# A change to a kernel

A Trainium2 kernel in raw Bass. Each change is traced through the code before it is run; then its result is given, and at the end why.

## The inputs

From the reference program:

~~~python
D_MODEL = 1024
BATCH = 1
SEQ = 256
DEPTH = 1
HEAD_DIM = 64
DIL_GROUPS = ((128, 1), (512, 4), (2048, 16))
N_DIL_GROUPS = 3
DIL_HEADS = 4
MOBA_HEADS = 8
MOBA_BLOCK = 256
MOBA_TOPK = 3
MOBA_Q_CHUNK = 16
N_SELF_HEADS = N_DIL_GROUPS * DIL_HEADS + MOBA_HEADS
REL_BUCKETS = 32
REL_MAX_DIST = 2048
N_MEM = 256
CROSS_HEADS = 4
CROSS_HEAD_DIM = 128
PEER_HEADS = 8
PEER_N_KEYS = 128
PEER_N_EXPERTS = PEER_N_KEYS * PEER_N_KEYS
PEER_KEY_DIM = 256
PEER_TOPK = 16
PEER_TOKEN_CHUNK = 128
RMS_EPS = 1e-6
NEG_INF = -1e30
DIL_WIDTH = N_DIL_GROUPS * 3 * DIL_HEADS * HEAD_DIM
MOBA_WIDTH = 3 * MOBA_HEADS * HEAD_DIM
GATE_WIDTH = 2 * D_MODEL
IN_COLS = DIL_WIDTH + MOBA_WIDTH + GATE_WIDTH
kernel_name = 'hybrid_dilated_moba_peer_layer'
_drawn_inputs = setup_inputs
def setup_inputs(seed: int = 0) -> dict:
    key = jax.random.key(seed)
    ks = jax.random.split(key, 20)
    f32 = jnp.float32
    D = D_MODEL
    def nrm(k, shape, scale):
        return jax.random.normal(k, shape, f32) * scale
    def gain(k, shape):
        return 1.0 + 0.05 * jax.random.normal(k, shape, f32)
    wa = DIL_HEADS * HEAD_DIM
    wb = MOBA_HEADS * HEAD_DIM
    wc = CROSS_HEADS * CROSS_HEAD_DIM
    return {
        'x': nrm(ks[0], (BATCH, SEQ, D), 1.0),
        'mem': nrm(ks[1], (BATCH, N_MEM, D), 1.0),
        'rel_bias': nrm(ks[2], (REL_BUCKETS, N_SELF_HEADS), 0.5),
        'g_mix': gain(ks[3], (DEPTH, D)),
        'w_in': nrm(ks[4], (DEPTH, D, IN_COLS), D ** -0.5),
        'b_gate': nrm(ks[5], (DEPTH, GATE_WIDTH), 0.02),
        'w_branch_a': nrm(ks[6], (DEPTH, wa, D), wa ** -0.5),
        'w_branch_b': nrm(ks[7], (DEPTH, wb, D), wb ** -0.5),
        'w_out': nrm(ks[8], (DEPTH, D, D), D ** -0.5),
        'g_cross': gain(ks[9], (DEPTH, D)),
        'g_mem': gain(ks[10], (DEPTH, D)),
        'w_q_cross': nrm(ks[11], (DEPTH, D, wc), D ** -0.5),
        'w_kv_cross': nrm(ks[12], (DEPTH, D, 2 * wc), D ** -0.5),
        'w_o_cross': nrm(ks[13], (DEPTH, wc, D), wc ** -0.5),
        'g_ffn': gain(ks[14], (DEPTH, D)),
        'w_q_peer': nrm(ks[15], (DEPTH, D, PEER_HEADS * PEER_KEY_DIM), D ** -0.5),
        'peer_sub_keys': nrm(ks[16], (DEPTH, 2, PEER_N_KEYS, PEER_KEY_DIM // 2), (PEER_KEY_DIM // 2) ** -0.5),
        'peer_u': nrm(ks[17], (DEPTH, PEER_N_EXPERTS, D), D ** -0.5),
        'peer_v': nrm(ks[18], (DEPTH, PEER_N_EXPERTS, D), 0.5),
        'g_final': gain(ks[19], (D,)),
    }
def setup_inputs(seed=0):
    import zlib
    import numpy as np
    out = dict(_drawn_inputs(seed))
    spreads = {}
    factors = {'b_gate': 5.849, 'g_cross': 2.932}
    for name, (base, spread) in spreads.items():
        noise = np.random.default_rng([zlib.crc32(name.encode()), seed]).standard_normal(out[name].shape)
        drawn = base * np.exp(spread * noise) if base else spread * noise
        out[name] = jnp.asarray(drawn.astype(out[name].dtype))
    for name, factor in factors.items():
        out[name] = (out[name] * factor).astype(out[name].dtype)
    return out
~~~

## The kernel

This version passes the check below. Parts that the changes do not touch are left out, as marked.

~~~python
from contextlib import ExitStack
import numpy as np
import concourse.bass as bass
from concourse import mybir
ALU = mybir.AluOpType
ACT = mybir.ActivationFunctionType
AX = mybir.AxisListType
F32 = mybir.dt.float32
F32R = mybir.dt.float32r
U32 = mybir.dt.uint32
P = 128
D = 1024
S = 256
TILES = S // P
CHUNKS = D // P
HEAD_DIM = 64
DIL_HEADS, DIL_GROUPS = 4, 3
MOBA_HEADS = 8
SELF_HEADS = DIL_HEADS * DIL_GROUPS + MOBA_HEADS
SOFTMAXES = DIL_HEADS + MOBA_HEADS
CROSS_HEADS, CROSS_DIM = 4, 128
PEER_HEADS, PEER_KEYS, TOPK = 8, 128, 16
EPS = 1e-6
MASKED = -1e30
# ... lines 25 to 31 stand in the diff
PANELS = ([f"qkv{j}" for j in range(15)] + [f"gate{j}" for j in range(8)]
          + ["branch_a", "branch_b0", "branch_b1", "kv0", "kv1"] + [f"out{j}" for j in range(4)] + ["kv2", "kv3"]
          + [f"qcross{j}" for j in range(2)] + [f"ocross{j}" for j in range(2)]
          + [f"qpeer{j}" for j in range(PEER_HEADS)])
RAW_RING = 2
SPLIT_RING = 3
RING = 8
GROUP = 2
DIAGS = 4
UNITS = TILES * PEER_HEADS
# ... lines 42 to 48 stand in the diff
QUERIES_FIRST = 3
SPLIT_AT_SLOT = 5
SPLIT_AFTER_GELU = 1
QUERY_AFTER_GROUP = 3
SCORES_AFTER_GROUP = 5
LAST_SPLIT = PANELS.index("qpeer2")
OWN_PLACE = SPLIT_RING
# ... lines 56 to 65 stand in the diff
    for n in range(ALL_FROM + TOPK):
        b = JOINS[n] if n in JOINS else waiting.pop(0)
        waiting.append(b)
        buffers.append(b)
# ... lines 70 to 73 left out
PLACE_OF = {"ocross1": OWN_PLACE, "qpeer0": PANELS.index("qcross0") % SPLIT_RING,
# ... lines 75 to 78 left out
    if PANELS[n] in PLACE_OF:
# ... lines 80 to 85 left out
    before = PANEL_BEFORE.get(name, PANELS[n - SPLIT_RING if n < LAST_SPLIT else n - 1])
# ... lines 87 to 96 left out
GATE_AFTER_TURN = {1: 2, 3: 3, 5: 4, 7: 5, 9: 6, 11: 7}
def product_order():
    order = []
    def add(name, engine):
# ... lines 101 to 110 stand in the diff
        if r in GATE_AFTER_SCORES:
            add(f"gate{GATE_AFTER_SCORES[r]}", "act")
    for r in range(SOFTMAXES + 1):
        if r < SOFTMAXES:
            for s in self_slots(r):
                add(f"probs_t{s}", ("act", "dve")[s % 2])
# ... lines 117 to 146 left out
        for half in range(2):
# ... lines 148 to 168 left out
def taken_count(name):
    return sum(1 for other, _ in PRODUCTS[:PLACE[name] + 1] if TAKER[other] == TAKER[name])
# ... lines 171 to 176 left out
def build(nc, x_in, mem_in, rel_bias, panels, keys_in, experts, gain_cols, gain_rows, ident_in,
          onehot_in, mask_in, iota_in, out):
    with ExitStack() as ctx:
        def sb(name, shape, dt=F32):
            return ctx.enter_context(nc.sbuf_tensor(name, shape, dt))
        def sem(name):
            return ctx.enter_context(nc.semaphore(name))
        line_dram = nc.dram_tensor("line_scratch", [LINE_COPIES, SELF_HEADS, LINE_PAD], F32)
        x = sb("x", [P, TILES, D])
        raw = sb("raw", [P, RAW_RING, PANEL])
# ... lines 187 to 194 left out
        ident = sb("ident", [P, P])
        gains = sb("gains", [P, 48])
        half_b = sb("half_b", [P, 16])
        iota = sb("iota", [P, PAIRS])
        keysT = sb("keysT", [P, 2, PEER_KEYS])
# ... lines 200 to 213 left out
        spare = sb("spare", [P, 1])
# ... lines 215 to 217 left out
        key_rest = sb("key_rest", [P, 2, PEER_KEYS])
        ranked = sb("ranked", [P, 2, 2, TOPK])
        ranked_i = sb("ranked_i", [P, 2, TOPK], U32)
        pairs = sb("pairs", [P, 2, PAIRS])
        pairs_rest = sb("pairs_rest", [P, PAIRS])
        top = sb("top", [P, TOPK])
        top_at = sb("top_at", [P, TOPK], U32)
        top_atf = sb("top_atf", [P, TOPK])
        expert_f = sb("expert_f", [P, TOPK])
        expert = sb("expert", [P, AHEAD, TOPK], U32)
        neg_top = sb("neg_top", [P, 1])
# ... lines 229 to 256 left out
        line = part(18944, LINE_PAD)
        line_mask = part(19328, LINE_PAD)
        onehot = part(19712, LINE_PAD)
        rel_sb = part(20096, SELF_HEADS)
        keys_rows = part(20160, 2, PEER_KEYS)
        mem_rows = part(20480, TILES, D)
        qcT = part(0, CROSS_HEADS, S)
        c_probs = part(1024, CROSS_HEADS, TILES * S)
        c_probsT = part(3072, 2, TILES * S)
        cross_xn = part(5120, TILES, D)
        ckT = part(9216, CROSS_HEADS, S)
        cV = part(10240, TILES, CROSS_HEADS * CROSS_DIM)
        pick = work[:].rearrange("p (k c) -> p k c", k=TOPK)
        ring = part(0, RING, 2 * D)
# ... lines 271 to 277 stand in the diff
        def at_buffer(b):
            return ring[:, b, :] if b < RING else late_ring[:, LATE[b - RING], :]
        def buffer_of(u, s):
            first = isinstance(u, int) and u < QUERY_UNITS
            return BUFFER_OF_SLOT[u * TOPK + s if first else ALL_FROM + s]
        def slot(u, s):
            return at_buffer(buffer_of(u, s))
        last_squares = slot(UNITS - 1, 0)[:, 0:D]
        gained = slot(UNITS - 1, 1)[:, 0:512]
        def landed_count(u, s):
# ... lines 288 to 290 left out
            before = BUFFER_OF_SLOT[:ALL_FROM].count(BUFFER_OF_SLOT[ALL_FROM + s])
            return u * 16 + 16 * (before - QUERY_UNITS + 1)
        def query_rows(h, t):
            return qpT[:, h % 2, :, (1 - t) * P:(2 - t) * P]
        def split_parts(n):
            place = split_place(n)
# ... lines 297 to 306 stand in the diff
        panel_in = [sem(f"panel_in{i}") for i in range(RAW_RING)]
        early_in = {name: sem(f"early_in_{name}") for name in LOADED_EARLY}
        w_hi_ready = sem("w_hi_ready")
        w_lo_ready = sem("w_lo_ready")
# ... lines 311 to 315 left out
        product_ready = sem("product_ready")
        taken = {"act": sem("taken_act"), "dve": sem("taken_dve")}
# ... lines 318 to 342 left out
        h_rows_ready = sem("h_rows_ready")
        route_step = sem("route_step")
        top_ready = sem("top_ready")
# ... lines 346 to 351 stand in the diff
        acts_ready = sem("acts_ready")
        diag_ready = sem("diag_ready")
        final_ready = sem("final_ready")
# ... lines 355 to 369 left out
        SMALL = 5
# ... lines 371 to 376 left out
        def wait_apart(eng, semaphore, value):
            eng.wait_ge(semaphore, value)
            eng.nop(nofuse=True)
        block = ctx.enter_context(nc.Block())
# ... lines 381 to 389 stand in the diff
            sp.dma_start(gains[:], gain_cols).then_inc(first_in, 16)
            load_panel(0)
            load_panel(1)
            sp.dma_start(iota[:], iota_in).then_inc(small_in, 16)
            sp.dma_start(rel_sb[0:rel_bias.shape[0]], rel_bias).then_inc(small_in, 16)
# ... lines 395 to 409 stand in the diff
                if name == "qkv2":
                    sp.wait_ge(taken["dve"], taken_count("line"))
                    sp.dma_start(line_dram.ap().rearrange("q h c -> h q c"),
                                 line[0:SELF_HEADS].unsqueeze(1).to_broadcast([SELF_HEADS, LINE_COPIES, LINE_PAD])
                                 ).then_inc(line_out, 16)
                if name in BIAS_AFTER:
                    a = BIAS_AFTER.index(name)
                    if a == 0:
                        sp.wait_ge(line_out, 16)
# ... lines 419 to 422 left out
                if name == "qcross0":
                    sp.wait_ge(merged_ready, CHUNKS // 2)
                    sp.dma_start(g_ffn_row, gain_rows[0:1].to_broadcast([P, D])).then_inc(rows_in, 16)
            sp.wait_ge(w_lo_ready, PANELS.index("qpeer4") + 1)
            sp.dma_start(g_final_row, gain_rows[1:2].to_broadcast([P, D])).then_inc(final_row_in, 16)
            for n, (t, half) in enumerate(((0, 0), (0, 1), (1, 1))):
                sp.wait_ge(final_ready, n + 1)
                cols = slice(half * 512, (half + 1) * 512)
                sp.dma_start(out[0, t * P:(t + 1) * P, cols], x[:, t, cols]).then_inc(out_done, 16)
            sp.wait_ge(out_done, 16 * 2 * TILES)
        @block.tensor
        def _(pe):
            def begin(name):
                n = PLACE[name]
                if n >= BANKS:
                    before = PRODUCTS[n - BANKS][0]
                    pe.wait_ge(taken[TAKER[before]], taken_count(before))
                return bank(name)
# ... lines 441 to 450 left out
            def turn(stage, xn):
                pe.wait_ge(xn_ready, NORM[stage] + 1)
                for c in range(4):
                    b = begin(f"turn_{stage}{c}")
                    for k in range(2):
                        for t in range(TILES):
                            mm = pe.transpose(b[:, k * S + t * P:k * S + (t + 1) * P],
                                              xn[:, t, (2 * c + k) * P:(2 * c + k + 1) * P], ident[:])
                    mm.then_inc(product_ready, 1)
            def channels_by_tokens(name, acts_t, stage=None):
                w = panel(name)
                b = begin(name)
                for blk in range(2):
                    for k in range(CHUNKS):
# ... lines 465 to 467 left out
                        mm = split_product(b[:, blk * S:(blk + 1) * S], cut(w, slice(None), slice(at, at + P)),
                                           cut(acts_t, slice(None), k, slice(None)), k == 0, k == CHUNKS - 1)
                mm.then_inc(product_ready, 1)
            def tokens_by_channels(name, acts_t):
                w = panel(name)
                b = begin(name)
                for t in range(TILES):
                    for k in range(CHUNKS):
                        mm = split_product(b[:, t * S:(t + 1) * S],
                                           cut(acts_t, slice(None), k, slice(t * P, (t + 1) * P)),
                                           cut(w, slice(None), slice(k * S, (k + 1) * S)), k == 0, k == CHUNKS - 1)
                mm.then_inc(product_ready, 1)
            def all_taken(name):
                for e in ("act", "dve"):
                    count = sum(1 for other, _ in PRODUCTS[:PLACE[name] + 1] if TAKER[other] == e)
                    if count:
                        pe.wait_ge(taken[e], count)
            h_pair = (h_hi, h_lo)
# ... lines 486 to 505 stand in the diff
                    b = begin(f"score{s}")
                    lo = HEAD_DIM * (head % 2)
                    q = qT[lo:lo + HEAD_DIM, head // 2, :]
                    k = kT[lo:lo + HEAD_DIM, head // 2, :]
                    pe.matmul(b[:, 0:P], q[:, 0:P], k[:, 0:P], start=True, stop=True)
                    pe.matmul(b[:, P:3 * P], q[:, P:S], k, start=True, stop=True).then_inc(product_ready, 1)
                if r in GATE_AFTER_SCORES:
                    channels_by_tokens(f"gate{GATE_AFTER_SCORES[r]}", h_pair)
            for r in range(SOFTMAXES + 1):
                if r < SOFTMAXES:
                    pe.wait_ge(probs_ready, r + 1)
                    for s in self_slots(r):
                        b = begin(f"probs_t{s}")
                        for i in range(3):
                            mm = pe.transpose(b[:, i * P:(i + 1) * P], probs[:, s, i * P:(i + 1) * P], ident[:])
                        mm.then_inc(product_ready, 1)
                if r in GATE_AFTER_TURN:
                    channels_by_tokens(f"gate{GATE_AFTER_TURN[r]}", h_pair)
                if r >= 1:
# ... lines 525 to 528 left out
                    for i, head in enumerate(heads):
# ... lines 530 to 532 left out
                        mm = pe.matmul(b[lo:lo + HEAD_DIM, P:S], v[:, 1, :], pt[:, S:3 * P],
                                       start=False, stop=(i == len(heads) - 1))
                    mm.then_inc(product_ready, 1)
            turn("mem", mem_rows)
            all_taken(f"self_o{SOFTMAXES - 1}")
            for branch, first_chunk, chunks in (("A", 0, 2), ("B", 2, 4)):
                for c in range(4):
# ... lines 540 to 542 left out
                    for i in range(2):
                        col = (2 * c + i) * P % width
                        for k in range(chunks):
                            at = k * width + col
                            mm = split_product(b[:, i * S:(i + 1) * S], cut(w, slice(None), slice(at, at + P)),
# ... lines 548 to 563 left out
            for n in range(CROSS_HEADS):
                b = begin(f"cross_score{n}")
                for t in range(TILES):
                    mm = pe.matmul(b[:, t * S:(t + 1) * S], qcT[:, n, t * P:(t + 1) * P], ckT[:, n, :],
# ... lines 568 to 575 left out
            for n in range(CROSS_HEADS + 1):
                if n < CROSS_HEADS:
                    b = begin(f"cross_probs_t{n}")
                    pe.wait_ge(c_probs_ready, n + 1)
                    for m in range(TILES):
                        for t in range(TILES):
                            mm = pe.transpose(b[:, m * S + t * P:m * S + (t + 1) * P],
                                              c_probs[:, n, t * S + m * P:t * S + (m + 1) * P], ident[:])
                    mm.then_inc(product_ready, 1)
                if n >= 1:
                    b = begin(f"cross_o{n - 1}")
                    all_taken(f"cross_probs_t{n - 1}")
                    for m in range(TILES):
                        mm = pe.matmul(b[:, 0:S], cV[:, m, (n - 1) * P:n * P],
# ... lines 590 to 593 left out
            def cross_output(t):
                for j in range(2):
                    w_high, w_low = panel(f"ocross{j}")
                    dst = y[:, t, j * 512:(j + 1) * 512]
                    for k in range(CROSS_HEADS):
# ... lines 599 to 602 left out
                        mm = pe.matmul(dst, o_low, w_high[:, cols], start=False, stop=False, skip_group_check=True)
                    mm.then_inc(product_ready, 1)
            def turn_rows(t):
                for half in range(2):
                    b = begin(f"turn{t}_{half}")
                    pe.wait_ge(taken["dve"], taken_count(f"ocross{half}_{t}"))
                    for i in range(4):
                        c = 4 * half + i
                        mm = pe.transpose(b[:, i * P:(i + 1) * P], h_rows[:, t, c * P:(c + 1) * P], ident[:])
                    mm.then_inc(product_ready, 1)
            def query(h, t):
                w = panel(f"qpeer{h}")
                b = begin(f"qpeer{h}_{t}")
                for k in range(CHUNKS):
                    if k % 4 == 0:
                        all_taken(f"turn{t}_{k // 4}")
                    mm = split_product(b[:, 0:S], cut(h_pair, slice(None), k, slice(t * P, (t + 1) * P)),
# ... lines 620 to 623 left out
                for p in range(2):
                    mm = pe.transpose(b[:, p * P:(p + 1) * P], query_rows(h, t)[:, p, :], ident[:])
# ... lines 626 to 628 left out
                for p in range(2):
                    mm = pe.matmul(b[:, p * P:(p + 1) * P], qpT[:, h % 2, p, t * P:(t + 1) * P], keysT[:, p, :],
                                   start=True, stop=True)
                mm.then_inc(product_ready, 1)
            def use_group(u, t, g):
                pe.wait_ge(diag_ready, u * (TOPK // GROUP) + (g + 1))
                for s in range(g * GROUP, (g + 1) * GROUP):
                    row = slot(u, s)
                    for half in range(2):
                        at = D + half * 512
                        mm = pe.matmul(y[:, t, half * 512:(half + 1) * 512], diag[:, s % DIAGS, :],
# ... lines 640 to 642 left out
            def key_score(h):
                b = begin(f"key_score{h}")
                all_taken(f"qpeer{h}")
                for t in range(TILES):
                    for p in range(2):
                        mm = pe.matmul(b[:, (2 * t + p) * P:(2 * t + p + 1) * P],
# ... lines 649 to 677 left out
            for s in range(SINGLES_FROM, TOPK):
                pe.wait_ge(last_diag, s - SINGLES_FROM + 1)
                row = slot(UNITS - 1, s)
                for half in range(2):
                    at = D + half * 512
                    mm = pe.matmul(y[:, 1, half * 512:(half + 1) * 512], diag[:, s % DIAGS, :],
                                   row[:, at:at + 512], start=False, stop=False, skip_group_check=True)
                    if s == TOPK - 1 and half == 0:
                        mm.then_inc(first_half_summed, 1)
                mm.then_inc(slot_free, 1)
        @block.scalar
        def _(act):
            split = [0]
            def split_panel(n):
# ... lines 692 to 698 stand in the diff
                split[0] += 1
            def pace(name):
                while split[0] <= min(PANELS.index(name) + 2, len(PANELS) - 1):
                    split_panel(split[0])
            def take(name):
                act.wait_ge(product_ready, PLACE[name] + 1)
                return bank(name)
            def took(instruction):
                instruction.then_inc(taken["act"], 1)
# ... lines 708 to 714 left out
            def roots(stage):
                n = NORM[stage]
                act.wait_ge(meansq_ready, n + 1)
                nc.scalar.activation(root[:, n, :], meansq[:, n, :], ACT.Sqrt).then_inc(root_ready, 1)
            def load_sqrt_table():
                nc.scalar.activation(spare[:, 0:1], row_sum[:, 0, 0:1], ACT.Sqrt)
            def turned(stage, dst, gain):
                for c in range(4):
                    b = take(f"turn_{stage}{c}")
                    for k in range(2):
# ... lines 725 to 745 stand in the diff
                b = take(f"gate{j}")
                for k in range(2):
                    at = 2 * j + k
                    i = nc.scalar.activation(gate_pair(j)[:, k, :], b[:, k * S:(k + 1) * S], ACT.Tanh,
                                             bias=half_b[:, at:at + 1], scale=0.5)
                took(i)
# ... lines 752 to 761 left out
            for r in range(SOFTMAXES + 1):
# ... lines 763 to 769 left out
                if r >= 1:
                    b = take(f"self_o{r - 1}")
                    self_o_high(nc.scalar.copy, r - 1, b, o_hi).then_inc(high_ready, 1)
# ... lines 773 to 935 left out
        def _(dve):
            def take(name):
                dve.wait_ge(product_ready, PLACE[name] + 1)
                return bank(name)
            def took(instruction):
                instruction.then_inc(taken["dve"], 1)
            split = [0]
            def split_panel(n):
                dve.wait_ge(w_hi_ready, n + 1)
                high, low = split_parts(n)
                nc.vector.tensor_tensor(low, raw_panel(n), high.bitcast(F32), ALU.subtract).then_inc(w_lo_ready, 1)
# ... lines 947 to 964 left out
            def turned(stage, hi, lo, gain):
                for c in range(4):
                    b = take(f"turn_{stage}{c}")
                    dve.wait_ge(high_ready, high_count(f"turn_{stage}{c}"))
                    for k in range(2):
                        n = 2 * c + k
                        i = nc.vector.scalar_tensor_tensor(lo[:, n, :], b[:, k * S:(k + 1) * S],
                                                           gains[:, gain + n:gain + n + 1],
                                                           hi[:, n, :].bitcast(F32), ALU.mult, ALU.subtract)
                    took(i)
            normalise("mix", x, mix_xn)
            dve.wait_ge(first_in, 32)
# ... lines 977 to 989 stand in the diff
                nc.vector.reciprocal(row_inv[:, r, :], row_sum[:, r, :]).then_inc(row_inv_ready, 1)
            dve.wait_ge(bias_in, 16 * (P // LINE_COPIES))
            for r in range(SOFTMAXES):
                s0, n = self_slots(r)[0], len(self_slots(r))
                for s, head in zip(self_slots(r), self_softmax_heads(r)):
                    b = take(f"score{s}")
                    nc.vector.scalar_tensor_tensor(probs[:, s, 0:P], b[:, 0:P], HEAD_DIM ** -0.5,
                                                   bias[:, head, P:S], ALU.mult, ALU.add)
                    took(nc.vector.scalar_tensor_tensor(probs[:, s, P:3 * P], b[:, P:3 * P], HEAD_DIM ** -0.5,
                                                        bias[:, head, :], ALU.mult, ALU.add))
                dve.wait_ge(taken["dve"], taken_count(f"score{s}"))
# ... lines 1001 to 1059 left out
            for h in range(CROSS_HEADS + 2):
# ... lines 1061 to 1068 left out
                if 1 <= h <= CROSS_HEADS:
                    b = take(f"cross_probs_t{h - 1}")
                    if h >= 3:
                        dve.wait_ge(product_ready, PLACE[f"cross_o{h - 3}"] + 1)
                    took(nc.vector.tensor_copy(c_probsT[:, (h - 1) % 2, :], b))
                if h >= 2:
                    b = take(f"cross_o{h - 2}")
                    dve.wait_ge(high_ready, high_count(f"cross_o{h - 2}"))
# ... lines 1077 to 1083 left out
            def turned_rows(t):
                for half in range(2):
                    b = take(f"turn{t}_{half}")
                    dve.wait_ge(high_ready, high_count(f"turn{t}_{half}"))
# ... lines 1088 to 1095 left out
            def rows_rstd(t):
                dve.wait_ge(ffn_root_ready, t + 1)
                nc.vector.reciprocal(rstd[:, FFN, t:t + 1], root[:, FFN, t:t + 1]).then_inc(ffn_rstd_ready, 1)
            split_panel(PANELS.index("qpeer0"))
            dve.wait_ge(rows_in, 16)
# ... lines 1101 to 1108 stand in the diff
            def route_step_of(u, k):
                if k == 0:
                    if isinstance(u, int) and u < PEER_HEADS:
                        dve.wait_ge(taken["act"], taken_count(f"key_score{u}_0" if u < QUERIES_FIRST
                                                              else f"key_score{u}"))
                    nc.vector.tensor_copy(key_cur[:].rearrange("p a b -> p (a b)"),
                                          scores[:, bass.ds(u * 2 * PEER_KEYS, 2 * PEER_KEYS)]
                                          ).then_inc(route_step, 1)
                elif k == 1:
                    after_step(u, 1)
                    nc.vector.max(ranked[:, 0, 0, 0:8], key_cur[:, 0, :])
                    nc.vector.max(ranked[:, 0, 1, 0:8], key_cur[:, 1, :]).then_inc(route_step, 1)
                elif k == 2:
                    after_step(u, 2)
                    nc.vector.match_replace(key_rest[:, 0, :], ranked[:, 0, 0, 0:8], key_cur[:, 0, :], -3e38)
                    nc.vector.match_replace(key_rest[:, 1, :], ranked[:, 0, 1, 0:8], key_cur[:, 1, :], -3e38
                                            ).then_inc(route_step, 1)
                elif k == 3:
                    after_step(u, 3)
                    nc.vector.max(ranked[:, 0, 0, 8:16], key_rest[:, 0, :])
                    nc.vector.max(ranked[:, 0, 1, 8:16], key_rest[:, 1, :]).then_inc(route_step, 1)
                elif k == 4:
# ... lines 1131 to 1134 left out
                    nc.vector.max_index(ranked_i[:, 1, 8:16], ranked[:, 0, 1, 8:16], key_rest[:, 1, :]
                                        ).then_inc(route_step, 1)
# ... lines 1137 to 1153 left out
                elif k == 8:
                    after_step(u, 8)
                    nc.vector.match_replace(pairs_rest[:], top[:, 0:8], pairs[:, 0, :], -3e38).then_inc(route_step, 1)
                elif k == 9:
                    after_step(u, 9)
                    nc.vector.max(top[:, 8:16], pairs_rest[:])
                    nc.vector.tensor_scalar(neg_top[:], top[:, 0:1], -1.0, None, ALU.mult).then_inc(route_step, 1)
                elif k == 10:
                    after_step(u, 10)
                    nc.vector.max_index(top_at[:, 0:8], top[:, 0:8], pairs[:, 0, :])
                    nc.vector.max_index(top_at[:, 8:16], top[:, 8:16], pairs_rest[:]).then_inc(top_ready, 1)
                elif k == 11:
                    wait_apart(dve, top_ready, u + 1)
                    nc.vector.tensor_copy(top_atf[:], top_at[:]).then_inc(route_step, 1)
                elif k == 12:
                    after_step(u, 11)
                    nc.vector.tensor_tensor(pick[:], top_atf[:].unsqueeze(2).to_broadcast([P, TOPK, PAIRS]),
                                            iota[:].unsqueeze(1).to_broadcast([P, TOPK, PAIRS]), ALU.is_equal
                                            ).then_inc(route_step, 1)
                elif k == 13:
                    after_step(u, 12)
                    nc.vector.tensor_tensor(pick[:], pick[:],
                                            pairs[:, 1, :].unsqueeze(1).to_broadcast([P, TOPK, PAIRS]), ALU.mult
                                            ).then_inc(route_step, 1)
                elif k == 14:
                    after_step(u, 13)
                    nc.vector.tensor_reduce(expert_f[:], pick[:], AX.X, ALU.add).then_inc(route_step, 1)
                elif k == 15:
                    after_step(u, 14)
                    flat = expert[:].rearrange("p a b -> p (a b)")
                    nc.vector.tensor_copy(flat[:, bass.ds((u % AHEAD) * TOPK, TOPK)], expert_f[:]
                                          ).then_inc(experts_ready, 1)
# ... lines 1186 to 1191 stand in the diff
                if not isinstance(u, int) or u:
                    nc.vector.tensor_copy(gate_now, gate_next)
                nc.vector.reciprocal(top_inv[:], top_sum[:]).then_inc(gate_step, 1)
                dve.wait_ge(gate_step, u * 2 + 1)
                nc.vector.tensor_scalar(gate_next, top_exp[:], top_inv[:, 0:1], None, ALU.mult
# ... lines 1197 to 1216 left out
            def last_weight_diag(s):
                dve.wait_ge(last_act, s - SINGLES_FROM + 1)
                dve.wait_ge(slot_free, (UNITS - 1) * TOPK + s - DIAGS + 1)
                nc.vector.tensor_scalar(diag[:, s % DIAGS, :], ident[:], acts[:, s:s + 1], gate_now[:, s:s + 1],
                                        ALU.mult, ALU.mult).then_inc(last_diag, 1)
            def use_unit(u, t, late_query=None, routed=True):
                for s in range(TOPK):
# ... lines 1224 to 1226 left out
                    if s == SPLIT_AT_SLOT and late_query is not None:
                        split_panel(PANELS.index(f"qpeer{late_query}"))
                    if isinstance(u, int) and u == 0 and s == 1:
                        gate_weights(1)
                    if routed:
                        route_step_of(u + AHEAD, s)
                weights_diag(u, TOPK // GROUP - 1)
# ... lines 1234 to 1240 stand in the diff
            rows_mean(1)
            gate_weights(0)
            rows_rstd(1)
            route(1)
# ... lines 1245 to 1247 left out
            dve.wait_ge(taken["act"], taken_count(f"key_score{PEER_HEADS - 1}"))
# ... lines 1249 to 1280 left out
            nc.vector.tensor_tensor(gained, y[:, 1, 0:512], g_final_row[:, 0:512], ALU.mult
                                    ).then_inc(scaled_by_gain, 1)
            dve.wait_ge(last_root_ready, 1)
            nc.vector.reciprocal(rstd[:, n, 1:2], root[:, n, 1:2]).then_inc(last_rstd_ready, 1)
            dve.wait_ge(last_rstd_ready, 1)
            nc.vector.scalar_tensor_tensor(x[:, 1, 512:D], y[:, 1, 512:D], rstd[:, n, 1:2], g_final_row[:, 512:D],
# ... lines 1287 to 1292 stand in the diff
                for t in range(TILES):
                    pr = probs[:, s0:s0 + n, t * P:t * P + (t + 1) * P]
                    i = nc.gpsimd.tensor_scalar(pr, pr, row_inv[:, r, t:t + 1], None, ALU.mult)
                i.then_inc(probs_ready, 1)
            for j in range(8):
                pool.wait_ge(taken["act"], taken_count(f"gate{j}"))
                g = gate_pair(j)
                nc.gpsimd.tensor_scalar(g, g, 0.5, 0.5, ALU.mult, ALU.add).then_inc(gates_ready, 1)
            for c in range(4):
                pool.wait_ge(taken["dve"], taken_count(f"branchB{c}"))
# ... lines 1303 to 1310 left out
            def issue(u, s, parity):
                nc.gpsimd.indirect_dma_start(
                    out=slot(u, s), out_offset=None, in_=experts,
# ... lines 1314 to 1322 stand in the diff
                        pool.wait_ge(taken["dve"], taken_count("ocross1_1"))
                    if n == FIRST_BUFFERS.index(10):
                        pool.wait_ge(product_ready, PLACE["qpeer1_1"] + 1)
                    if n in JOINS:
                        early = [name for name in LOADED_EARLY if LOADED_EARLY[name] == JOINS[n]][0]
                        pool.wait_ge(w_lo_ready, PANELS.index(early) + 1)
# ... lines 1329 to 1331 left out
            def gather_unit(u, parity, joins=()):
                pool.wait_ge(experts_ready, u + 1)
                for s in range(TOPK):
                    n = ALL_FROM + s
                    if n in joins:
                        pool.wait_ge(product_ready, PLACE[f"qpeer{PEER_HEADS - 1}"] + 1)
# ... lines 1338 to 1372 left out
def shape_constants():
    bucket = distance_buckets()
    onehot = np.zeros((32, LINE_PAD), np.float32)
# ... lines 1376 to 1380 left out
        onehot[bucket[dist], at] = 1.0
# ... lines 1382 to 1386 left out
    iota = np.broadcast_to(np.arange(PAIRS, dtype=np.float32), (P, PAIRS)).copy()
    return np.eye(P, dtype=np.float32), onehot, mask, iota
# ... lines 1389 to 1391 left out
def kernel(**inputs):
# ... lines 1393 to 1397 left out
    panels = np.ascontiguousarray(np.concatenate([
# ... lines 1399 to 1404 left out
    ident, onehot, mask, iota = shape_constants()
# ... lines 1406 to 1420 left out
~~~

## The check

Each version is built for the chip and then run in the instruction-level simulator with its race detector on. The run must end, and the outputs must be finite and agree with the reference within bounds. A version can fail by a data race, a semaphore race, a deadlock, NaN or inf, wrong values, a read of memory that it has not written, or a refusal by the build. The simulator fills memory that was never written with NaN and refuses most reads of bytes that still belong to an earlier tile.

## Change 1, to the kernel above

~~~diff
--- before.py
+++ after.py
@@ -25,7 +25,9 @@
 LINE = 383
 LINE_PAD = 384
 LINE_COPIES = 16
-BIAS_AFTER = [f"qkv{4 + a}" for a in range(P // LINE_COPIES)]
+BIAS_AFTER = [f"qkv{j}" for j in (4, 5, 7, 8, 9, 11, 12, 13)]
+MEM_AFTER = "qkv14"
+MEM_NORM_AT = 13
 PAIR_ROWS = [(0, 1, 16), (1, 1, 8), (2, 1, 5), (3, 1, 4), (4, 1, 3), (5, 3, 2), (8, 8, 1)]
 PAIRS = sum(n * w for _, n, w in PAIR_ROWS)
 PANEL = 2048
@@ -42,7 +44,7 @@
 SLOTS = UNITS * TOPK
 BUFFERS = 16
 SINGLES_FROM = 12
-OWN_PLACE_OVER = 2
+OWN_PLACE_OVER = 1
 GAIN_ROW_OVER = 5
 AHEAD = 2
 SOFTMAX_AFTER = 6
@@ -56,10 +58,12 @@
 QUERY_UNITS = PEER_HEADS - QUERIES_FIRST
 ALL_FROM = QUERY_UNITS * TOPK
 BANKS = 4
-LOADED_EARLY = {"qpeer5": 6, "qpeer6": 7, "qpeer7": 8}
-EARLY_BEHIND = {"kv0": "qpeer5", "kv1": "qpeer6", "qpeer2": "qpeer7"}
-FIRST_BUFFERS = [0, 1, 2, 3, 4, 5, 9, 10, 11, 12, 13]
-JOINS = {48: 6, 64: 7, ALL_FROM + 5: 8, ALL_FROM + 6: 14, ALL_FROM + 7: 15}
+OVER_SCORES = "over_scores"
+LOADED_EARLY = {"qpeer2": OVER_SCORES, "qpeer5": 6, "qpeer6": 7, "qpeer7": 1}
+EARLY_BEHIND = {"kv0": "qpeer5", "kv1": "qpeer6", "kv2": "qpeer2", "qpeer1": "qpeer7"}
+RAW_LOADED = [name for name in PANELS if name not in LOADED_EARLY]
+FIRST_BUFFERS = [0, 8, 2, 3, 4, 5, 9, 10, 11, 12, 13]
+JOINS = {48: 6, 64: 7, ALL_FROM + 5: 1, ALL_FROM + 6: 14, ALL_FROM + 7: 15}
 def ring_order():
     waiting, user = list(FIRST_BUFFERS), {}
     buffers, before = [], []
@@ -101,10 +105,11 @@
         order.append((name, engine))
     for c in range(4):
         add(f"turn_mix{c}", "both")
-    add("line", "dve")
-    add("keys", "act")
     for j in range(15):
         add(f"qkv{j}", "act")
+        if j == 0:
+            add("line", "dve")
+            add("keys", "act")
     for r in range(SOFTMAXES):
         for s in self_slots(r):
             add(f"score{s}", "dve")
@@ -271,7 +276,7 @@
         scores = arena[:, 16384:16384 + TILES * PEER_HEADS * 2 * PEER_KEYS]
         h_rows = part(20480, TILES, D)
         g_ffn_row = part(11264, D)
-        g_final_row = raw[:, (len(PANELS) - 2) % RAW_RING, 0:D]
+        g_final_row = raw[:, RAW_LOADED.index("qpeer4") % RAW_RING, 0:D]
         LATE = [2 * SPLIT_RING, 2 * SPLIT_RING + 1] + [
             i * SPLIT_RING + j for j in range(SPLIT_RING) if j != LAST_PLACE for i in range(2)] + [
             i * SPLIT_RING + LAST_PLACE for i in range(2)]
@@ -297,10 +302,14 @@
             return (own_hi[:], own_lo[:]) if place == OWN_PLACE else (w_hi[:, place, :], w_lo[:, place, :])
         def raw_panel(n):
             name = PANELS[n]
-            return at_buffer(LOADED_EARLY[name]) if name in LOADED_EARLY else raw[:, n % RAW_RING, :]
+            if name not in LOADED_EARLY:
+                return raw[:, RAW_LOADED.index(name) % RAW_RING, :]
+            place = LOADED_EARLY[name]
+            return scores[:, PEER_HEADS * 2 * PEER_KEYS:] if place == OVER_SCORES else at_buffer(place)
         ps = ctx.enter_context(nc.psum_tensor("ps", [P, BANKS, 512], F32))
         y = ctx.enter_context(nc.psum_tensor("y", [P, TILES, D], F32))
         first_in = sem("first_in")
+        spare_set = sem("spare_set")
         small_in = sem("small_in")
         x_loaded = [sem(f"x_loaded{t}") for t in range(TILES)]
         mem_loaded = sem("mem_loaded")
@@ -346,6 +355,8 @@
         top_exp_ready = sem("top_exp_ready")
         gate_step = sem("gate_step")
         experts_ready = sem("experts_ready")
+        first_experts_ready = sem("first_experts_ready")
+        picks_summed = sem("picks_summed")
         slot_in = [sem(f"slot_in{i}") for i in range(BUFFERS)]
         slot_free = sem("slot_free")
         dots_ready = sem("dots_ready")
@@ -381,9 +392,10 @@
         @block.sync
         def _(sp):
             def load_panel(n):
-                if n >= RAW_RING:
-                    sp.wait_ge(w_lo_ready, n - RAW_RING + 1)
-                sp.dma_start(raw[:, n % RAW_RING, :], panels[n]).then_inc(panel_in[n % RAW_RING], 16)
+                i = RAW_LOADED.index(PANELS[n])
+                if i >= RAW_RING:
+                    sp.wait_ge(w_lo_ready, PANELS.index(RAW_LOADED[i - RAW_RING]) + 1)
+                sp.dma_start(raw_panel(n), panels[n]).then_inc(panel_in[i % RAW_RING], 16)
             for t in range(TILES):
                 sp.dma_start(x[:, t, :], x_in[0, t * P:(t + 1) * P, :]).then_inc(x_loaded[t], 16)
             sp.dma_start(ident[:], ident_in).then_inc(first_in, 16)
@@ -395,15 +407,16 @@
             sp.dma_start(onehot[0:rel_bias.shape[0]], onehot_in).then_inc(small_in, 16)
             sp.dma_start(line_mask[0:SELF_HEADS], mask_in).then_inc(small_in, 16)
             sp.dma_start(keys_rows, keys_in.rearrange("p k c -> k p c")).then_inc(small_in, 16)
-            sp.dma_start(mem_rows, mem_in.rearrange("b (t p) d -> p (b t) d", p=P)).then_inc(mem_loaded, 16)
             for n, name in enumerate(PANELS):
                 if n < RAW_RING:
                     continue
                 if name not in LOADED_EARLY:
                     load_panel(n)
+                if name == MEM_AFTER:
+                    sp.dma_start(mem_rows, mem_in.rearrange("b (t p) d -> p (b t) d", p=P)).then_inc(mem_loaded, 16)
                 if name in EARLY_BEHIND:
                     early = EARLY_BEHIND[name]
-                    last_use = "ocross1_1" if early == "qpeer7" else f"probs_t{SELF_HEADS - 1}"
+                    last_use = f"cross_o{CROSS_HEADS - 1}" if early == "qpeer7" else f"probs_t{SELF_HEADS - 1}"
                     sp.wait_ge(product_ready, PLACE[last_use] + 1)
                     sp.dma_start(raw_panel(PANELS.index(early)), panels[PANELS.index(early)]
                                  ).then_inc(early_in[early], 16)
@@ -486,20 +499,21 @@
             o = (o_hi, o_lo)
             pe.wait_ge(first_in, 32)
             turn("mix", mix_xn)
-            pe.wait_ge(small_in, 16 * SMALL)
-            nb = rel_bias.shape[0]
-            b = begin("line")
-            pe.matmul(b[0:SELF_HEADS, 0:LINE_PAD], rel_sb[0:nb], onehot[0:nb],
-                      start=True, stop=True).then_inc(product_ready, 1)
-            b = begin("keys")
-            for p in range(2):
-                mm = pe.transpose(b[:, p * P:(p + 1) * P], keys_rows[:, p, :], ident[:])
-            mm.then_inc(product_ready, 1)
             for j in range(15):
                 if j in VALUE_PANELS:
                     tokens_by_channels(f"qkv{j}", h_pair)
                 else:
                     channels_by_tokens(f"qkv{j}", h_pair, "mix" if j == 0 else None)
+                if j == 0:
+                    pe.wait_ge(small_in, 16 * SMALL)
+                    nb = rel_bias.shape[0]
+                    b = begin("line")
+                    pe.matmul(b[0:SELF_HEADS, 0:LINE_PAD], rel_sb[0:nb], onehot[0:nb],
+                              start=True, stop=True).then_inc(product_ready, 1)
+                    b = begin("keys")
+                    for p in range(2):
+                        mm = pe.transpose(b[:, p * P:(p + 1) * P], keys_rows[:, p, :], ident[:])
+                    mm.then_inc(product_ready, 1)
             all_taken("qkv14")
             for r in range(SOFTMAXES):
                 for s, head in zip(self_slots(r), self_softmax_heads(r)):
@@ -692,7 +706,8 @@
                 if PANELS[n] in LOADED_EARLY:
                     act.wait_ge(early_in[PANELS[n]], 16)
                 else:
-                    act.wait_ge(panel_in[n % RAW_RING], 16 * (n // RAW_RING + 1))
+                    i = RAW_LOADED.index(PANELS[n])
+                    act.wait_ge(panel_in[i % RAW_RING], 16 * (i // RAW_RING + 1))
                 if n >= SPLIT_RING:
                     act.wait_ge(product_ready, PLACE[place_free_behind(n)] + 1)
                 nc.scalar.copy(split_parts(n)[0], raw_panel(n)).then_inc(w_hi_ready, 1)
@@ -725,21 +740,24 @@
                         i = nc.scalar.activation(dst[:, 2 * c + k, :], b[:, k * S:(k + 1) * S], ACT.Copy,
                                                  scale=gains[:, gain + 2 * c + k:gain + 2 * c + k + 1])
                     i.then_inc(high_ready, 1)
+            act.wait_ge(spare_set, 1)
+            nc.scalar.activation(spare[:, 0:1], spare[:, 0:1], ACT.Sqrt)
             squares("mix", x)
             roots("mix")
             act.wait_ge(first_in, 32)
             split_panel(0)
             turned("mix", h_hi, CHUNKS)
-            b = take("keys")
-            took(nc.scalar.copy(keysT[:].rearrange("p a b -> p (a b)"), b[:, 0:2 * P]))
             for j in range(15):
                 pace(f"qkv{j}")
-                if j == 1:
+                if j == MEM_NORM_AT:
                     act.wait_ge(mem_loaded, 16)
                     squares("mem", mem_rows)
                     roots("mem")
                 b = take(f"qkv{j}")
                 took(copy_qkv(nc.scalar.copy, j, b, qT, kT, vv))
+                if j == 0:
+                    b = take("keys")
+                    took(nc.scalar.copy(keysT[:].rearrange("p a b -> p (a b)"), b[:, 0:2 * P]))
             act.wait_ge(half_b_ready, 1)
             def take_gate(j):
                 pace(f"gate{j}")
@@ -977,13 +995,14 @@
             nc.vector.tensor_scalar(half_b[:], gains[:, 32:48], 0.5, None, ALU.mult).then_inc(half_b_ready, 1)
             split_panel(0)
             turned("mix", h_hi, h_lo, CHUNKS)
-            dve.wait_ge(small_in, 16 * SMALL)
-            b = take("line")
-            took(nc.vector.tensor_tensor(line[0:SELF_HEADS], b[0:SELF_HEADS, 0:LINE_PAD], line_mask[0:SELF_HEADS],
-                                         ALU.add))
             for j in range(15):
                 pace(f"qkv{j}")
-                if j == 1:
+                if j == 0:
+                    dve.wait_ge(small_in, 16 * SMALL)
+                    b = take("line")
+                    took(nc.vector.tensor_tensor(line[0:SELF_HEADS], b[0:SELF_HEADS, 0:LINE_PAD],
+                                                 line_mask[0:SELF_HEADS], ALU.add))
+                if j == MEM_NORM_AT:
                     normalise("mem", mem_rows, mem_rows)
             def self_inverse(r):
                 dve.wait_ge(exp_ready, r + 1)
@@ -1101,8 +1120,8 @@
             gained_rows(0)
             turned_rows(0)
             rows_mean(0)
+            rows_rstd(0)
             split_panel(PANELS.index("qpeer1"))
-            rows_rstd(0)
             STEPS = 14
             def after_step(u, k):
                 wait_apart(dve, route_step, u * STEPS + k)
@@ -1186,6 +1205,58 @@
             def route(u):
                 for k in range(16):
                     route_step_of(u, k)
+            def route_first():
+                dve.wait_ge(taken["act"], taken_count("key_score0_0"))
+                now = scores[:, 0:2 * PEER_KEYS].rearrange("p (a k) -> p a k", a=2)
+                half = TOPK // 2
+                def equal(picks):
+                    return nc.vector.tensor_tensor(pick[:, picks], top_atf[:, picks].unsqueeze(2).to_broadcast(
+                        [P, half, PAIRS]), iota[:].unsqueeze(1).to_broadcast([P, half, PAIRS]), ALU.is_equal)
+                def times_pairs(picks):
+                    return nc.vector.tensor_tensor(pick[:, picks], pick[:, picks], pairs[:, 1, :].unsqueeze(
+                        1).to_broadcast([P, half, PAIRS]), ALU.mult)
+                best, rest = slice(0, half), slice(half, TOPK)
+                nc.vector.max(ranked[:, 0, 0, best], now[:, 0, :]).then_inc(route_step, 1)
+                nc.vector.max(ranked[:, 0, 1, best], now[:, 1, :]).then_inc(route_step, 1)
+                after_step(0, 2)
+                nc.vector.match_replace(key_rest[:, 0, :], ranked[:, 0, 0, best], now[:, 0, :], -3e38)
+                nc.vector.match_replace(key_rest[:, 1, :], ranked[:, 0, 1, best], now[:, 1, :], -3e38
+                                        ).then_inc(route_step, 1)
+                after_step(0, 3)
+                nc.vector.max(ranked[:, 0, 0, rest], key_rest[:, 0, :])
+                nc.vector.max(ranked[:, 0, 1, rest], key_rest[:, 1, :]).then_inc(route_step, 1)
+                after_step(0, 4)
+                nc.vector.max_index(ranked_i[:, 0, best], ranked[:, 0, 0, best], now[:, 0, :])
+                nc.vector.max_index(ranked_i[:, 1, best], ranked[:, 0, 1, best], now[:, 1, :])
+                nc.vector.max_index(ranked_i[:, 0, rest], ranked[:, 0, 0, rest], key_rest[:, 0, :])
+                nc.vector.max_index(ranked_i[:, 1, rest], ranked[:, 0, 1, rest], key_rest[:, 1, :]
+                                    ).then_inc(route_step, 1)
+                for k in (5, 6, 7):
+                    route_step_of(0, k)
+                after_step(0, 8)
+                nc.vector.max_index(top_at[:, best], top[:, best], pairs[:, 0, :])
+                nc.vector.match_replace(pairs_rest[:], top[:, best], pairs[:, 0, :], -3e38).then_inc(route_step, 1)
+                after_step(0, 9)
+                nc.vector.tensor_copy(top_atf[:, best], top_at[:, best])
+                nc.vector.max(top[:, rest], pairs_rest[:])
+                nc.vector.tensor_scalar(neg_top[:], top[:, 0:1], -1.0, None, ALU.mult).then_inc(route_step, 1)
+                after_step(0, 10)
+                nc.vector.max_index(top_at[:, rest], top[:, rest], pairs_rest[:]).then_inc(top_ready, 1)
+                equal(best).then_inc(route_step, 1)
+                after_step(0, 11)
+                times_pairs(best)
+                wait_apart(dve, top_ready, 1)
+                nc.vector.tensor_copy(top_atf[:, rest], top_at[:, rest]).then_inc(route_step, 1)
+                after_step(0, 12)
+                nc.vector.tensor_reduce(expert_f[:, best], pick[:, best], AX.X, ALU.add)
+                equal(rest).then_inc(route_step, 1)
+                after_step(0, 13)
+                nc.vector.tensor_copy(expert[:, 0, best], expert_f[:, best]).then_inc(first_experts_ready, 1)
+                times_pairs(rest).then_inc(route_step, 1)
+                after_step(0, 14)
+                nc.vector.tensor_reduce(expert_f[:, rest], pick[:, rest], AX.X, ALU.add).then_inc(picks_summed, 1)
+                dve.wait_ge(picks_summed, 1)
+                nc.vector.tensor_copy(expert[:, 0, rest], expert_f[:, rest]).then_inc(experts_ready, 1)
             gate_now, gate_next = gate[:, 0, :], gate[:, 1, :]
             def gate_weights(u):
                 dve.wait_ge(top_exp_ready, u + 1)
@@ -1234,7 +1305,7 @@
                 dve.wait_ge(diag_ready, u * (TOPK // GROUP) + TOPK // GROUP)
                 if routed:
                     gate_weights(u + AHEAD)
-            route(0)
+            route_first()
             gained_rows(1)
             split_panel(PANELS.index("qpeer2"))
             turned_rows(1)
@@ -1287,6 +1358,7 @@
                                            ALU.mult, ALU.mult).then_inc(final_ready, 1)
         @block.gpsimd
         def _(pool):
+            nc.gpsimd.memset(spare[:], 1.0).then_inc(spare_set, 1)
             for r in range(SOFTMAXES):
                 pool.wait_ge(row_inv_ready, r + 1)
                 s0, n = self_slots(r)[0], len(self_slots(r))
@@ -1314,9 +1386,12 @@
                     in_offset=bass.IndirectOffsetOnAxis(ap=expert[:, parity, s:s + 1], axis=0),
                 ).then_inc(slot_in[buffer_of(u, s)], 16)
             for u in range(QUERY_UNITS):
-                pool.wait_ge(experts_ready, u + 1)
                 for s in range(TOPK):
                     n = u * TOPK + s
+                    if n == 0:
+                        pool.wait_ge(first_experts_ready, 1)
+                    elif s == (TOPK // 2 if u == 0 else 0):
+                        pool.wait_ge(experts_ready, u + 1)
                     if n == OWN_PLACE_OVER:
                         pool.wait_ge(product_ready, PLACE["ocross1_1"] + 1)
                     if n == GAIN_ROW_OVER:
~~~

### Trace

1. Hunks in order.
   - Constants: `BIAS_AFTER` spaced out; `MEM_AFTER`, `MEM_NORM_AT` new.
   - `OWN_PLACE_OVER` 2→1.
   - Buffers: qpeer2 goes early over `scores`, qpeer7 goes from buffer 8 to 1, `FIRST_BUFFERS` and `JOINS` exchange 1 and 8, `RAW_LOADED` new.
   - Product order: line, keys after qkv0.
   - `g_final_row` raw place; `raw_panel`; semaphores `spare_set`, `first_experts_ready`, `picks_summed`.
   - SP: `load_panel`, mem load position, wait for qpeer7.
   - PE, ACT, DVE: line/keys moved, mem norm at 13; ACT warms Sqrt on `spare`.
   - DVE: `rows_rstd(0)` before the qpeer1 split; `route_first` replaces `route(0)`.
   - Pool: memset of `spare`; waits of the first gathers.

2. Raw ring. qkv0..14 are 0–14, gates 15–22, kv2 is 32, ocross1 37, qpeer0..7 38–45. `RAW_LOADED` equals the panel index up to 39, then qpeer3=40, qpeer4=41. First trip: panel 2 waits `w_lo_ready` 1 and uses raw 0. qpeer3 waits for qpeer0's split (39), raw 0; qpeer4 waits for qpeer1's (40), raw 1. ACT waits `panel_in[i % 2]` for 16*(i//2+1): qpeer3 needs 336 on ring 0, its 21st load (i=0,2,…,40). The counts agree.

3. Does `g_final_row` hit a live panel? It is raw[41 % 2 = 1], loaded after `sp.wait_ge(w_lo_ready, PANELS.index("qpeer4") + 1)` = 43. qpeer4 is the last load into raw 1, so its two readers are done.

4. Line and keys. Places: turn_mix 0–3, qkv0 4, line 5, keys 6, qkv1 7. Line uses bank 1 behind turn_mix1, keys bank 2, qkv2 (8) waits for qkv0, qkv3 (9) for line's DVE take. ACT takes qkv0 then keys, in product order, so `taken_count` stays true. `small_in` reaches 16*5 from iota, rel_sb, onehot, mask, keys_rows, all issued before the panel loop; mem has its own semaphore.

5. Can SP and DVE block each other on line? SP at qkv2 first does `load_panel(2)` and only then waits for line's take. ACT's `pace("qkv0")` splits 1 and 2, and panel 2 is already issued. Split 2 needs no product, since n < SPLIT_RING. DVE's `pace` body is left out; if alike, line is then reached. Of the panels PE needs only panel 0 for line, besides `small_in`. No cycle shows.

6. Mem at 13. SP issues mem after `load_panel(14)`, which wants `w_lo_ready` 13, the qkv12 split, made by pacing before j=13. At j=13 ACT paces to panel 15: its load follows the mem DMA and wants 14. Panel 15 also needs place 0, freed by an earlier product that PE can reach, as ACT has taken through qkv12. ACT then waits `mem_loaded`, which needs nothing further from ACT. The scratch that `squares` writes is in left-out lines; it is not guessed at. Bias loads: eight names, a=0 at qkv4, still behind `line_out`; their total stays 16*8.

7. `spare`: Pool memset, `act.wait_ge(spare_set, 1)`, in-place Sqrt of 1.0. The later `load_sqrt_table` writes it from ACT too, behind the wait for `meansq_ready` in `roots("mix")`, which DVE raises after the squares. The value is finite and written first.

8. qpeer7 in buffer 1. The ring buffer holds part offsets 2048–4096, overlapping `c_probs` (1024–3072) and `c_probsT` (3072–4096). SP waits for cross_o3's product. All c_probs transposes and c_probsT reads precede it on PE, and its inputs' writers precede those reads. `qcT` ends at 1024. Other views of these bytes are in left-out lines.
   Could a gather overwrite it before the split? The order is the old one with 1 and 8 exchanged, so buffer 1 first appears at ALL_FROM+5; the printed `gather_unit` wait for qpeer7's product closes that, since the product needs both split halves.

9. Buffer 8 is now slot 1. `LATE[0]` = 6, the place behind the three split places. Slot 1 waits for ocross1_1's product through `OWN_PLACE_OVER = 1`. Previously this buffer received a raw load behind the same product, and buffer 9 (place 7) is gathered at slot 6. Slot 2 comes after the same wait.

10. qpeer2 over scores. `scores` is arena 16384–20480; `[:, 2048:]` is 18432–20480, 2048 wide, one panel. It overlaps line, mask, onehot, rel_sb and keys_rows (to 20416), and stops at mem_rows. Load behind kv2: `load_panel(32)` waits for out2's low split, and probs_t19's product is awaited. Line, keys and the line copy out are long done. What lies at 18432–18944 is in left-out lines.
    Can a score land before the split? The upper half holds t=1 scores. Those need queries at t=1, hence turn1's takes, and DVE runs `split_panel(PANELS.index("qpeer2"))` before `turned_rows(1)`. Its completed take therefore follows the split's read. Units 0–2 at t=0 write only 0–768.

11. `route_first` counting. Two maxes give `route_step` 2; match_replace 3; maxes 4; four max_index 5; k=5,6,7 give 8; second match_replace 9; `neg_top` 10; equal(best) 11; `top_atf` rest 12; equal(rest) 13; times(rest) 14. That equals STEPS, so `route(1)` starts at 14. `top_ready`, `experts_ready` get one each.

12. Its data. `top_at[best]` precedes the increment to 9 and is copied after 9. `top_atf[best]` precedes 10, read by equal(best) after 10. times_pairs(best) runs after 11 and carries no increment, but the copy giving 12 is behind it on strict-FIFO VectorE; the reduce waits for 12. Reduce(best) precedes 13; its copy follows 13. `top_at[rest]` is guarded by `top_ready`, equal(rest) by 12, times(rest) by 13, reduce(rest) by 14, the last copy by `picks_summed`. No same-engine dependency relies on adjacency. Shapes: pick half [P,8,50], reduced to [P,8].

13. `key_cur` is not written for unit 0. The printed steps that read it (k=1,2) and the index step are replaced with `now`; k=5–7 are left out, though their inputs should be `ranked`. `now` is guarded by key_score0_0's take and unit 0's scores are not rewritten.

14. First gathers. n=0 waits `first_experts_ready`; s=8 waits `experts_ready` 1; u≥1 waits at s=0. Slots 0–7 read `expert[:,0,s]`, bytes disjoint from the half still being written. n=7 (buffer 10) waits for qpeer1_1, needing DVE after `route_first`, which waits for nothing from Pool. No cycle.

15. `rows_rstd(0)` earlier waits for ACT's root, whose mean DVE has just issued. The ACT order is left out; a cycle would need ACT to want qpeer1's low split before the root, and nothing printed shows it.

16. Weighing: no printed line fails. The riskiest new access is qpeer2's DMA into upper `scores`; its later writers are closed by the split standing before `turned_rows(1)`, while its earlier tenant at 18432–18944 is unseen. The forecast is a pass, with the hidden arena views as the main doubt.

Verdict before the run: it passes the check (chance of passing: 77 in 100).

### Result

The version passed the check.

## Why change 1 passed

A near version deadlocked:

~~~text
DeadlockException: Deadlock detected!
simulate(): machine quiescent with 15 timeline(s) still parked — deadlock:
  Core 0: DVE waits for an instruction of its own.
  The program has branches, so an instruction said to be still to come may never run.
  Core 0: DVE is stuck at I-4464 (EventSemaphore, just before kernel.py:1157): route_step (Sem148) is 4 and must be >= 5. DVE I-4466 (TensorCopy, kernel.py:1158) would add 1, but comes 2 instructions after this wait, on the same engine; 121 more instructions would add to it.
[cut]
~~~

From that version to this one (the hunks that bear on the fault; one other is left out):

~~~diff
--- before.py
+++ after.py
@@ -1216,14 +1217,14 @@
                         1).to_broadcast([P, half, PAIRS]), ALU.mult)
                 best, rest = slice(0, half), slice(half, TOPK)
-                nc.vector.max(ranked[:, 0, 0, best], now[:, 0, :])
+                nc.vector.max(ranked[:, 0, 0, best], now[:, 0, :]).then_inc(route_step, 1)
                 nc.vector.max(ranked[:, 0, 1, best], now[:, 1, :]).then_inc(route_step, 1)
-                after_step(0, 1)
+                after_step(0, 2)
                 nc.vector.match_replace(key_rest[:, 0, :], ranked[:, 0, 0, best], now[:, 0, :], -3e38)
                 nc.vector.match_replace(key_rest[:, 1, :], ranked[:, 0, 1, best], now[:, 1, :], -3e38
                                         ).then_inc(route_step, 1)
-                after_step(0, 2)
+                after_step(0, 3)
                 nc.vector.max(ranked[:, 0, 0, rest], key_rest[:, 0, :])
                 nc.vector.max(ranked[:, 0, 1, rest], key_rest[:, 1, :]).then_inc(route_step, 1)
-                after_step(0, 3)
+                after_step(0, 4)
                 nc.vector.max_index(ranked_i[:, 0, best], ranked[:, 0, 0, best], now[:, 0, :])
                 nc.vector.max_index(ranked_i[:, 1, best], ranked[:, 0, 1, best], now[:, 1, :])
@@ -1233,27 +1234,27 @@
                 for k in (5, 6, 7):
                     route_step_of(0, k)
-                after_step(0, 7)
+                after_step(0, 8)
                 nc.vector.max_index(top_at[:, best], top[:, best], pairs[:, 0, :])
                 nc.vector.match_replace(pairs_rest[:], top[:, best], pairs[:, 0, :], -3e38).then_inc(route_step, 1)
-                after_step(0, 8)
+                after_step(0, 9)
                 nc.vector.tensor_copy(top_atf[:, best], top_at[:, best])
                 nc.vector.max(top[:, rest], pairs_rest[:])
                 nc.vector.tensor_scalar(neg_top[:], top[:, 0:1], -1.0, None, ALU.mult).then_inc(route_step, 1)
-                after_step(0, 9)
+                after_step(0, 10)
                 nc.vector.max_index(top_at[:, rest], top[:, rest], pairs_rest[:]).then_inc(top_ready, 1)
                 equal(best).then_inc(route_step, 1)
-                after_step(0, 10)
+                after_step(0, 11)
                 times_pairs(best)
                 wait_apart(dve, top_ready, 1)
                 nc.vector.tensor_copy(top_atf[:, rest], top_at[:, rest]).then_inc(route_step, 1)
-                after_step(0, 11)
+                after_step(0, 12)
                 nc.vector.tensor_reduce(expert_f[:, best], pick[:, best], AX.X, ALU.add)
                 equal(rest).then_inc(route_step, 1)
-                after_step(0, 12)
+                after_step(0, 13)
                 nc.vector.tensor_copy(expert[:, 0, best], expert_f[:, best]).then_inc(first_experts_ready, 1)
                 times_pairs(rest).then_inc(route_step, 1)
-                after_step(0, 13)
-                nc.vector.tensor_reduce(expert_f[:, rest], pick[:, rest], AX.X, ALU.add).then_inc(route_step, 1)
                 after_step(0, 14)
+                nc.vector.tensor_reduce(expert_f[:, rest], pick[:, rest], AX.X, ALU.add).then_inc(picks_summed, 1)
+                dve.wait_ge(picks_summed, 1)
                 nc.vector.tensor_copy(expert[:, 0, rest], expert_f[:, rest]).then_inc(experts_ready, 1)
             gate_now, gate_next = gate[:, 0, :], gate[:, 1, :]
~~~

`route_first` drops unit 0's copy into `key_cur`, which is the step that gives the first `route_step` increment in `route_step_of`. It then calls `route_step_of(0, k)` for k = 5, 6, 7, whose waits keep the ordinary numbering. The place easiest to break is therefore the count on reaching k = 5.

In the near version the first `max` had no increment. The pair of maxes gave 1, `match_replace` 2, the second maxes 3, and the four `max_index` 4. k = 5 waits for 5. The message says exactly this: `route_step (Sem148) is 4 and must be >= 5`, with the next increment, I-4466, behind that wait on DVE itself.

Here `nc.vector.max(ranked[:, 0, 0, best], now[:, 0, :]).then_inc(route_step, 1)` supplies the missing one: 2, 3, 4, 5. Steps 5 to 7 give 8 and the renumbered waits run to 14, equal to `STEPS = 14`.

The near version's increments would also have totalled 14. The extra one is balanced by moving the last reduce to `picks_summed`, so `route(1)` starts from 14. A total of 15 would let every `u * STEPS + k` wait pass one step early (not run).

The rule comes from code and message: an engine cannot pass a wait whose missing increment lies behind it in its own stream.

The trace in hindsight. The forecast was right. Step 11 decided it: it recounts 2, 3, 4, 5, then 8, and ends at 14. It took one increment each for k = 5, 6, 7 from left-out bodies; the message confirms that k = 5 waits for 5 and adds 1. Step 16 ranked the `scores` load as riskiest, whereas the near version broke in the `route_step` count. Left-out lines carried DVE's `pace` in step 5, the `squares` scratch in step 6, other arena views in steps 8 and 10, `late_ring` in step 9, the inputs of k = 5 to 7 in step 13, and ACT's order in step 15. The pass settles these doubts for the simulator, not for the chip.

To carry over. When a shortened first pass mixes its own steps with calls to a shared step function that waits on absolute counts, recount the semaphore on entry to each shared call, and also the total handed to the next unit.
